# A change to a kernel

A Trainium2 kernel in Tile for eight cores. Each change is traced through the code before it is run; then its result is given, and at the end why.

## The inputs

From the reference program:

~~~python
D_MODEL = 2048
BATCH = 1
SEQ = 256
DEPTH = 2
N_MIXERS = 2
HGRN_EXPAND = 128
HGRN_HEADS = D_MODEL // HGRN_EXPAND
HGRN_F_DIM = HGRN_HEADS * HGRN_EXPAND
HGRN_I_DIM = D_MODEL
HGRN_HEAD_I = HGRN_I_DIM // HGRN_HEADS
CHUNK = 64
CONV_WIDTH = 3
D_FF = 5632
EPS = 1e-6
N_HGRN = (DEPTH + 1) // 2
N_SC = DEPTH // 2
kernel_name = "hgrn2_shortconv_interleaved_trunk"
_drawn_inputs = setup_float32
def setup_float32(seed: int = 0) -> dict:
    key = jax.random.key(0)
    ks = jax.random.split(key, 16)
    f32 = jnp.float32
    def w(k, shape, fan_in):
        return jax.random.normal(k, shape, f32) * (fan_in ** -0.5)
    def gain(k, shape):
        return 1.0 + 0.02 * jax.random.normal(k, shape, f32)
    return {
        "x": jax.random.normal(ks[0], (BATCH, SEQ, D_MODEL), f32),
        "norm_mix": gain(ks[1], (DEPTH, D_MODEL)),
        "norm_ffn": gain(ks[2], (DEPTH, D_MODEL)),
        "hgrn_w_in": w(ks[3], (N_HGRN, D_MODEL, 2 * HGRN_F_DIM + 2 * HGRN_I_DIM), D_MODEL),
        "hgrn_lb_table": 0.1 * jax.random.normal(ks[4], (DEPTH + 1, HGRN_F_DIM), f32),
        "hgrn_out_norm": gain(ks[5], (N_HGRN, HGRN_I_DIM)),
        "hgrn_w_out": w(ks[6], (N_HGRN, HGRN_I_DIM, D_MODEL), HGRN_I_DIM),
        "sc_w_in": w(ks[7], (N_SC, D_MODEL, 3 * D_MODEL), D_MODEL),
        "sc_conv": w(ks[8], (N_SC, CONV_WIDTH, D_MODEL), CONV_WIDTH),
        "sc_w_out": w(ks[9], (N_SC, D_MODEL, D_MODEL), D_MODEL),
        "ffn_w_up": w(ks[10], (DEPTH, D_MODEL, 2 * D_FF), D_MODEL),
        "ffn_conv": w(ks[11], (DEPTH, CONV_WIDTH, 2 * D_FF), CONV_WIDTH),
        "ffn_w_down": w(ks[12], (DEPTH, D_FF, D_MODEL), D_FF),
        "final_norm": gain(ks[13], (D_MODEL,)),
    }
def setup_float32(seed=0):
    import zlib
    import numpy as np
    out = dict(_drawn_inputs(seed))
    spreads = {}
    factors = {'hgrn_lb_table': 7.612, 'hgrn_out_norm': 3.49, 'final_norm': 7.726, 'norm_ffn': 5.137}
    for name, (base, spread) in spreads.items():
        noise = np.random.default_rng([zlib.crc32(name.encode()), seed]).standard_normal(out[name].shape)
        drawn = base * np.exp(spread * noise) if base else spread * noise
        out[name] = __import__('jax').numpy.asarray(drawn.astype(out[name].dtype))
    for name, factor in factors.items():
        out[name] = (out[name] * factor).astype(out[name].dtype)
    return out
def setup_inputs():
    return {k: jnp.asarray(v).astype(jnp.bfloat16) for k, v in setup_float32(0).items()}
~~~

## The kernel

This version passes the check below. Parts that the changes do not touch are left out, as marked.

~~~python
import numpy as np
import ml_dtypes
from concourse import bass, mybir
A = mybir.AluOpType
F = mybir.ActivationFunctionType
X = mybir.AxisListType.X
BF = mybir.dt.bfloat16
F32 = mybir.dt.float32
ALL = ("core_a", "core_b", "hbm")
LEVELS = (64, 32, 16, 8)
EPS = 1e-6
FMIN = 2.0e-9
WARM = 7
DEPTH_Q = 3
def input_shard_spec():
    return {
        "hgrn_lb_table": (None, ALL),
        "hgrn_out_norm": (None, ALL),
        "hgrn_w_out": (None, None, ALL),
        "sc_conv": (None, None, ALL),
        "sc_w_out": (None, None, ALL),
        "norm_ffn": (None, ALL),
# ... lines 23 to 25 left out
def _constants():
    t = np.arange(128)
    T, U = t[:, None], t[None, :]
    def pre(m):
        return ((T <= U) & (T // m == U // m)).astype(np.float32)
    def suf(m):
        return ((T > U) & (T // m == U // m)).astype(np.float32)
# ... lines 33 to 44 left out
def kernel(tc, ins, outs):
    nc = tc.nc
    te, ve, se, ge, sy = nc.tensor, nc.vector, nc.scalar, nc.gpsimd, nc.sync
# ... lines 48 to 50 left out
    NCC = const_np.shape[1]
# ... lines 52 to 56 left out
    ):
        def T(shape, dt, name, bufs=1):
            return sb.tile(shape, dt, name=name, tag=name, bufs=bufs)
        def W(shape, name, off):
            return wp.tile(shape, BF, name=name, offset=off)
# ... lines 62 to 68 left out
        def E(shape, dt, name, alias=None):
            off = cursor["e"] if alias is None else late[alias][0]
            if alias is None:
                cursor["e"] += nbytes(shape, dt)
            late[name] = (off,)
            return ov.tile(shape, dt, name=name, offset=off)
        def L(shape, dt, name, bufs=1):
            b = nbytes(shape, dt)
            if ("L", name) not in late:
                late["L", name] = [cursor["l"], 0]
                cursor["l"] += b * bufs
            st = late["L", name]
            off = st[0] + (st[1] % bufs) * b
            st[1] += 1
            return ov.tile(shape, dt, name=f"{name}_{st[1]}", offset=off)
        def acc(name):
            return pp.tile([128, 512], F32, name=name, tag="acc", bufs=6)
        def sm(name, dt=F32):
            return pp.tile([128, 512 if dt == F32 else 1024], dt, name=name, tag="sm", bufs=2)
        recv = {}
        for h in range(2):
# ... lines 90 to 92 left out
            recv["a2a", h] = T([128, 8, 256], BF, f"rv_a{h}")
        ident = T([128, 128], BF, "ident")
        ident32 = T([128, 128], F32, "ident32")
        cst = E([128, NCC], BF, "cst")
        ones = T([128, 1], BF, "ones")
        mhalf = T([128, 1], F32, "mhalf")
        evr = T([22, 128], BF, "evr")
        ev = T([128, 22], F32, "ev")
        lvr = T([82, 128], BF, "lvr")
        lv = T([128, 82], F32, "lv")
        hres = T([128, 2, 256], F32, "hres")
        queue = []
        def ld(dst, src):
            i = sy.dma_start(out=dst, in_=src)
            if len(queue) >= 22:
                tc.add_manual_dep(
                    i.ins, queue[-DEPTH_Q].ins.name,
                    mybir.DependencyInfo(mybir.DependencyClass.Sync, mybir.DependencyReason.DATA),
                    reason="keep the load queue short",
                )
            queue.append(i)
        groups = [list(range(8))]
        all_recv = [t[:] for t in recv.values()]
        with tc.manual_schedule(), tc.collective(replica_groups=groups, shared_outs=all_recv, sems=16) as cc:
            slot = [0]
            def send(dst, src, a2a=False):
                s = cc.sems[slot[0]]
                slot[0] += 1
                if a2a:
                    inc = cc.remote_dma_broadcast_einops(dst[:], src[:], remote_sem=s, rearrange="R p S f -> S p R f")
                else:
                    inc = cc.remote_dma_broadcast_einops(dst[:], src[:], remote_sem=s, repeat="R p f -> S p R f")
                cc.wait_inc(s, inc, acquire=[dst[:]])
            xin = E([128, 2, 2048], BF, "xin")
            for c in range(2):
                sy.dma_start(out=xin[:, 0, c * 1024:(c + 1) * 1024], in_=ins["x"][0, 0:128, c * 1024:(c + 1) * 1024])
            se.dma_start(out=ident[:], in_=ident_d[:])
            se.dma_start(out=evr[0:16, :], in_=ins["norm_mix"][0, :].rearrange("(r p) -> r p", p=128))
            se.dma_start(out=evr[16:22, :], in_=ins["hgrn_lb_table"][:, :].rearrange("k (r p) -> (k r) p", p=128))
            for c in range(2):
                sy.dma_start(out=xin[:, 1, c * 1024:(c + 1) * 1024], in_=ins["x"][0, 128:256, c * 1024:(c + 1) * 1024])
            pid = sy.partition_id()
            wi = ins["hgrn_w_in"][0].rearrange("(k p) n -> p k n", p=128)
            wparts = {}
            for n, (nm, off) in enumerate((("q", 0), ("f", 1), ("v", 2), ("g", 3))):
                wt = W([128, 16, 256], "w_" + nm, 8192 * n)
                wparts[nm] = wt
                for k0 in range(0, 16, 4):
                    ld(wt[:, k0:k0 + 4, :], wi[:, k0:k0 + 4, bass.ds(pid * 256 + 2048 * off, 256)])
                if nm == "f":
                    ld(cst[:], const_d[:])
            wout = W([128, 16, 256], "w_out", 32768)
            for k0 in range(0, 16, 4):
                ld(wout[:, k0:k0 + 4, :], ins["hgrn_w_out"][0].rearrange("(k p) n -> p k n", p=128)[:, k0:k0 + 4, :])
            xo = T([128, 2, 256], BF, "xo")
            ld(xo[:], ins["x"][0].rearrange("(h t) f -> t h f", t=128)[:, :, bass.ds(pid * 256, 256)])
            def rows(r0, n, src):
                ge.dma_start(out=lvr[r0:r0 + n, :], in_=src)
            def late_rows():
                gpid = ge.partition_id()
                rows(0, 2, ins["hgrn_out_norm"][0, :].rearrange("(r p) -> r p", p=128))
                rows(2, 4, ins["norm_ffn"][:, :].rearrange("k (r p) -> (k r) p", p=128))
                rows(6, 2, ins["norm_mix"][1, bass.ds(gpid * 256, 256)].rearrange("(r p) -> r p", p=128))
                rows(8, 2, ins["final_norm"][:].rearrange("(r p) -> r p", p=128))
                rows(10, 6, ins["sc_conv"][0].rearrange("k (r p) -> (k r) p", p=128))
                for l in range(2):
                    b = 16 + 33 * l
                    fc = ins["ffn_conv"][l]
                    for k in range(3):
                        rows(b + 5 * k, 5, fc[k, bass.ds(gpid * 704, 640)].rearrange("(r p) -> r p", p=128))
                        rows(b + 15 + 5 * k, 5, fc[k, bass.ds(gpid * 704 + 5632, 640)].rearrange("(r p) -> r p", p=128))
                    ge.dma_start(out=lvr[b + 30:b + 33, 0:64], in_=fc[:, bass.ds(gpid * 704 + 640, 64)])
                    ge.dma_start(out=lvr[b + 30:b + 33, 64:128], in_=fc[:, bass.ds(gpid * 704 + 6272, 64)])
            warm = E([128, 512], BF, "warm")
            ve.memset(warm[:], 0.0)
            pw = acc("pw")
            for _ in range(WARM):
                te.matmul(pw[:], warm[:, 0:128], warm[:], start=True, stop=True)
            ve.memset(ones[:], 1.0)
            ve.memset(mhalf[:], -0.5)
            ksz = [E([128, 4, 2, 128], BF, f"ks{h}") for h in range(2)]
            for h in range(2):
                ve.memset(ksz[h][:], 0.0)
            ve.tensor_copy(out=ident32[:], in_=ident[:])
            xT = E([128, 16, 256], BF, "xT")
            ssx = T([128, 2], F32, "ssx")
            sq_junk = E([128, 2048], BF, "sq_junk")
            for h in range(2):
                for b in range(4):
                    px = pp.tile([128, 4, 128], BF, name="px", tag="acc", bufs=6)
                    for j in range(4):
                        te.transpose(px[:, j, :], xin[:, h, (4 * b + j) * 128:(4 * b + j + 1) * 128], ident[:])
                    if h == 0 and b == 0:
                        pev = sm("pev", BF)
                        te.transpose(pev[:, 0:22], evr[:, :], ident[0:22, 0:22])
                        ve.tensor_copy(out=ev[:], in_=pev[:, 0:22])
                    hs = slice(h * 128, (h + 1) * 128)
                    if (h, b) in ((0, 1), (0, 3), (1, 2)):
                        for j in range(4):
                            se.activation(out=xT[:, 4 * b + j, hs], in_=px[:, j, :], func=F.Copy, scale=ev[:, 4 * b + j:4 * b + j + 1])
                    else:
                        ve.tensor_tensor(
                            out=xT[:, 4 * b:4 * b + 4, hs], in0=px[:],
                            in1=ev[:, 4 * b:4 * b + 4].unsqueeze(2).to_broadcast([128, 4, 128]), op=A.mult,
                        )
                if h == 1:
                    for hh in range(2):
                        se.activation(out=sq_junk[:], in_=xin[:, hh, :], func=F.Square, accum_out=ssx[:, hh:hh + 1])
            def rs_from(ss, name, width=1):
                ms = T([128, width], F32, name + "_ms", 2)
                ve.tensor_scalar(out=ms[:], in0=ss, scalar1=1.0 / 2048, scalar2=EPS, op0=A.mult, op1=A.add)
                r = T([128, width], F32, name + "_rs", 2)
                ge.tensor_tensor(out=r[:], in0=ms[:], in1=mhalf[:, 0:1].to_broadcast([128, width]), op=A.pow)
                return r
            def bcast_rs(col, dst):
                p = sm("pb")
                te.matmul(p[:, 0:128], col.to_broadcast([128, 128]), ident32[:], start=True, stop=True)
                se.activation(out=dst, in_=p[:, 0:128], func=F.Copy)
            lbt = T([128, 3, 2], F32, "lbt")
            lbm = T([128, 2], F32, "lbm")
            e3 = ev[:, 16:22].rearrange("p (k r) -> p k r", r=2)
            ve.tensor_tensor(out=lbm[:], in0=e3[:, 0, :], in1=e3[:, 1, :], op=A.max)
            ve.tensor_tensor(out=lbm[:], in0=lbm[:], in1=e3[:, 2, :], op=A.max)
            ve.tensor_tensor(out=lbt[:], in0=e3, in1=lbm[:].unsqueeze(1).to_broadcast([128, 3, 2]), op=A.subtract)
            se.activation(out=lbt[:], in_=lbt[:], func=F.Exp)
            ve.tensor_tensor(out=lbm[:], in0=lbt[:, 0, :], in1=lbt[:, 1, :], op=A.add)
            ve.tensor_tensor(out=lbm[:], in0=lbm[:], in1=lbt[:, 2, :], op=A.add)
            lb = T([128, 2], F32, "lb")
            ve.reciprocal(out=lbm[:], in_=lbm[:])
            ve.tensor_tensor(out=lb[:], in0=lbt[:, 0, :], in1=lbm[:], op=A.mult)
            rsx = rs_from(ssx[:], "rsx", 2)
            late_rows()
            rsxB = E([128, 256], F32, "rsxB")
            pq = [acc("pq0"), acc("pq1")]
            for k in range(16):
                for j in range(2):
                    te.matmul(pq[j][:, 0:256], wparts["q"][:, k, j * 128:(j + 1) * 128], xT[:, k, :], start=k == 0, stop=k == 15)
            plb = sm("plb")
            for j in range(2):
                te.matmul(plb[:, j * 128:(j + 1) * 128], lb[:, j:j + 1].to_broadcast([128, 128]), ident32[:], start=True, stop=True)
            lbB = E([128, 256], F32, "lbB")
            c1B = E([128, 256], F32, "c1B")
            ve.tensor_scalar(out=lbB[:], in0=plb[:, 0:256], scalar1=FMIN, scalar2=None, op0=A.max)
            ve.tensor_scalar(out=c1B[:], in0=plb[:, 0:256], scalar1=-1.0, scalar2=1.0, op0=A.mult, op1=A.add)
            for h in range(2):
                bcast_rs(rsx[:, h:h + 1], rsxB[:, h * 128:(h + 1) * 128])
            pf = [acc("pf0"), acc("pf1")]
            for k in range(16):
                for h in range(2):
                    te.matmul(pf[h][:, 0:256], xT[:, k, h * 128:(h + 1) * 128], wparts["f"][:, k, :], start=k == 0, stop=k == 15)
            qr = E([128, 2, 256], F32, "qr", "sq_junk")
            sgq = E([128, 2, 256], F32, "sgq")
            qa = E([128, 2, 256], BF, "qa")
            for j in range(2):
                ve.tensor_tensor(out=qr[:, j, :], in0=pq[j][:, 0:256], in1=rsxB[:], op=A.mult)
            se.activation(out=sgq[:], in_=qr[:], func=F.Sigmoid)
            ve.scalar_tensor_tensor(out=qa[:], in0=qr[:], scalar=128.0 ** -0.5, in1=sgq[:], op0=A.mult, op1=A.mult)
            sf = [E([128, 256], F32, f"sf{h}") for h in range(2)]
            for h in range(2):
                se.activation(out=sf[h][:], in_=pf[h][:, 0:256], func=F.Sigmoid, scale=rsx[:, h:h + 1])
            hi, lo, kT, lg = [], [], [], []
            for h in range(2):
                ve.tensor_tensor(out=sf[h][:], in0=sf[h][:], in1=c1B[:], op=A.mult)
                ve.tensor_tensor(out=sf[h][:], in0=sf[h][:], in1=lbB[:], op=A.add)
                lg.append(E([128, 256], F32, f"lg{h}"))
                se.activation(out=lg[h][:], in_=sf[h][:], func=F.Ln)
                kT.append(E([128, 256], BF, f"kT{h}"))
                ve.tensor_scalar(out=kT[h][:], in0=sf[h][:], scalar1=-1.0, scalar2=1.0, op0=A.mult, op1=A.add)
                hi.append(E([128, 256], BF, f"hi{h}"))
                lo.append(E([128, 256], BF, f"lo{h}"))
                ve.tensor_copy(out=hi[h][:], in_=lg[h][:])
                ve.tensor_tensor(out=lo[h][:], in0=lg[h][:], in1=hi[h][:], op=A.subtract)
            pv = [acc("pv0"), acc("pv1")]
            for k in range(16):
                for h in range(2):
                    te.matmul(pv[h][:, 0:256], xT[:, k, h * 128:(h + 1) * 128], wparts["v"][:, k, :], start=k == 0, stop=k == 15)
            va = [E([128, 256], BF, f"va{h}") for h in range(2)]
            for h in range(2):
                se.activation(out=va[h][:], in_=pv[h][:, 0:256], func=F.Copy, scale=rsx[:, h:h + 1])
            NB = 512
            elv = [E([128, 2, 512], BF, f"elv{h}") for h in range(2)]
# ... lines 274 to 307 left out
            def g_proj(h):
                for j in range(2):
                    for k in range(16):
                        te.matmul(pg[h][:, j * 128:(j + 1) * 128], wparts["g"][:, k, j * 128:(j + 1) * 128],
                                  xT[:, k, h * 128:(h + 1) * 128], start=k == 0, stop=k == 15)
            gr = E([128, 2, 256], F32, "gr", "sq_junk")
            sgg = E([128, 2, 256], BF, "sgg")
            def col(i):
                return lv[:, i:i + 1]
            MK = NB + 384
# ... lines 318 to 323 left out
            def mults(h):
                qh = qa[:, :, h * 128:(h + 1) * 128]
                for li, m in enumerate(LEVELS):
                    o = li * 128
                    ve.tensor_tensor(
                        out=qs[h][:, li].rearrange("p h (b m) -> p h b m", m=m),
                        in0=qh.rearrange("p h (b two m) -> p h b two m", two=2, m=m)[:, :, :, 1, :],
                        in1=elv[h][:, :, o:o + 64].rearrange("p h (b m) -> p h b m", m=m), op=A.mult)
                    ve.tensor_tensor(
                        out=ksz[h][:, li].rearrange("p h (b two m) -> p h b two m", two=2, m=m)[:, :, :, 0, :],
                        in0=kk[h][:].rearrange("p h (b two m) -> p h b two m", two=2, m=m)[:, :, :, 0, :],
                        in1=elv[h][:, :, o + 64:o + 128].rearrange("p h (b m) -> p h b m", m=m), op=A.mult)
                ve.tensor_tensor(out=qb[h][:], in0=qh, in1=eq[h][:], op=A.mult)
                ve.tensor_tensor(out=kb[h][:], in0=kk[h][:], in1=ek[h][:], op=A.mult)
                if h == 0:
                    ve.tensor_tensor(out=kw[:], in0=kT[0][:], in1=ksuf[:], op=A.mult)
                else:
                    ve.tensor_tensor(out=qpre[:], in0=qh, in1=epre[:], op=A.mult)
            def amat(h):
                for j in range(2):
                    pa = acc("pa")
                    for li in range(4):
                        te.matmul(pa[:, li * 64:(li + 1) * 64], ksz[h][:, li, j, :], qs[h][:, li, j, :], start=True, stop=True)
                    te.matmul(pa[:, 256:384], kb[h][:, j, :], qb[h][:, j, :], start=True, stop=True)
                    ve.tensor_tensor(out=at[h][:, j, :], in0=pa[:, 0:384], in1=cst[:, MK:MK + 384], op=A.mult)
                if h == 0:
                    pst = sm("pst")
                    for j in range(2):
                        te.matmul(pst[:, j * 128:(j + 1) * 128], kw[:, j * 128:(j + 1) * 128], va[0][:, j * 128:(j + 1) * 128], start=True, stop=True)
                    se.activation(out=sbf[:], in_=pst[:, 0:256].rearrange("p (j v) -> p j v", j=2), func=F.Copy)
            def msg_tile():
                return T([128, 258], BF, "msg", 4)
            def stat(sqt, msg):
                p = sm("pstat")
                for j in range(2):
                    te.matmul(p[:, j:j + 1], sqt[:, j, :], ones[:], start=True, stop=True)
                ve.tensor_copy(out=msg[:, 256:258], in_=p[:, 0:2])
            def omat(h):
                po = acc("po")
                for j in range(2):
                    v_ = va[h][:, j * 128:(j + 1) * 128]
                    oj = po[:, j * 128:(j + 1) * 128]
                    te.matmul(oj, v_, at[h][:, j, 256:384], start=True, stop=False)
                    if h == 1:
                        te.matmul(oj, sbf[:, j, :], qpre[:, j, :], start=False, stop=False)
                    for li, m in enumerate(LEVELS):
                        te.matmul(oj.rearrange("p (b two m) -> p b two m", two=2, m=m)[:, :, 1, :], v_,
                                  at[h][:, j, li * 64:(li + 1) * 64].rearrange("p (b m) -> p b m", m=m),
                                  start=False, stop=li == 3)
                msg = msg_tile()
                sqt = T([128, 2, 128], BF, "sqt", 2)
                pov = po[:, 0:256].rearrange("p (j t) -> p j t", j=2)
                se.activation(out=sqt[:], in_=pov, func=F.Square)
                for j in range(2):
                    ve.scalar_tensor_tensor(out=msg[:, j * 128:(j + 1) * 128], in0=po[:, j * 128:(j + 1) * 128],
                                            scalar=col(j), in1=sgg[:, j, h * 128:(h + 1) * 128], op0=A.mult, op1=A.mult)
                stat(sqt, msg)
                send(recv["o", h], msg)
            plv = sm("plv", BF)
            te.transpose(plv[:, 0:82], lvr[:, :], ident[0:82, 0:82])
            ve.tensor_copy(out=lv[:], in_=plv[:, 0:82])
            def gate(h):
                hs = slice(h * 128, (h + 1) * 128)
                ve.tensor_tensor(out=gr[:, :, hs], in0=pg[h][:, 0:256].rearrange("p (j t) -> p j t", j=2),
                                 in1=rsxB[:, hs].unsqueeze(1).to_broadcast([128, 2, 128]), op=A.mult)
                se.activation(out=sgg[:, :, hs], in_=gr[:, :, hs], func=F.Silu)
            g_proj(0)
            mults(0)
            amat(0)
            gate(0)
            g_proj(1)
            omat(0)
            mults(1)
            amat(1)
            gate(1)
            omat(1)
            us = L([128, 11, 258], F32, "us")
            wrem = L([128, 2048], BF, "wrem")
            act = [L([128, 6, 128], BF, f"act{h}") for h in range(2)]
            us2 = L([128, 2, 258], F32, "us2")
            for h in range(2):
                ve.memset(act[h][64:128, 5, :], 0.0)
            ve.memset(wrem[64:128, :], 0.0)
            ve.memset(us[:, :, 0:2], 0.0)
            ve.memset(us2[:, :, 0:2], 0.0)
            rsB = {}
            def recv_rs(key, h, want_sq=False):
                st = recv[key, h][:, :, 256:258]
                ss = T([128, 1], F32, "ss", 2)
                ve.tensor_reduce(out=ss[:], in_=st, axis=mybir.AxisListType.XY, op=A.add)
                return rs_from(ss[:], "rs")
            def bcast_new(r):
                t = T([128, 128], F32, "rsBt", 4)
                bcast_rs(r[:, 0:1], t[:])
                return t
            def push_h(h, c0, key):
                hv = hres[:, :, h * 128:(h + 1) * 128]
                sqt = T([128, 2, 128], BF, "sqt", 2)
                se.activation(out=sqt[:], in_=hv, func=F.Square)
                msg = msg_tile()
                for j in range(2):
                    ve.tensor_scalar(out=msg[:, j * 128:(j + 1) * 128], in0=hres[:, j, h * 128:(h + 1) * 128],
                                     scalar1=col(c0 + j), scalar2=None, op0=A.mult)
                def finish():
                    stat(sqt, msg)
                    send(recv[key, h], msg)
                return finish
            def out_proj(wt, key, h, hooks={}):
                p = acc("pout")
                for i in range(32):
# ... lines 434 to 436 left out
                    te.matmul(p[:, j * 128:(j + 1) * 128], wt[:, k, j * 128:(j + 1) * 128],
                              recv[key, h][:, k // 2, (k % 2) * 128:(k % 2) * 128 + 128], start=k == 0, stop=k == 15)
                return p
            pxo = sm("pxo", BF)
            for h in range(2):
                for j in range(2):
                    te.transpose(pxo[:, (h * 2 + j) * 128:(h * 2 + j + 1) * 128], xo[:, h, j * 128:(j + 1) * 128], ident[:])
            ve.tensor_copy(out=hres[:].rearrange("p j (h t) -> p h j t", h=2),
                           in_=pxo[:, 0:512].rearrange("p (h j t) -> p h j t", h=2, j=2))
            def load_up(l):
                wt = W([128, 16, 1472], f"w_up{l}", 47104)
                src = ins["ffn_w_up"][l].rearrange("(k p) n -> p k n", p=128)
                for c0, cn, kk_ in ((0, 256, 4), (256, 448, 2)):
                    for k0 in range(0, 16, kk_):
                        ld(wt[:, k0:k0 + kk_, c0:c0 + cn], src[:, k0:k0 + kk_, bass.ds(pid * 704 + c0, cn)])
                        ld(wt[:, k0:k0 + kk_, 768 + c0:768 + c0 + cn], src[:, k0:k0 + kk_, bass.ds(pid * 704 + 5632 + c0, cn)])
                return wt
            def load_down(l):
                wt = W([128, 5, 2048], f"w_dn{l}", 0)
                src = ins["ffn_w_down"][l]
                for k in range(5):
                    for c in range(2):
                        ld(wt[:, k, c * 1024:(c + 1) * 1024], src[k * 128:(k + 1) * 128, c * 1024:(c + 1) * 1024])
                ld(wrem[0:64, :], src[640:704, :])
                return wt
            def ffn_up_pair(l, wt, h, key, p, rbs):
                cb = 16 + 33 * l
                nb = 2 if p < 5 else 1
# ... lines 465 to 501 left out
            def ffn_down(wt, h):
                m = L([128, 8, 256], BF, "am", 2)
                for b in range(4):
                    ps = acc("pdn")
                    for jj in range(4):
                        j = 4 * b + jj
                        for k in range(6):
                            lw = wt[:, k, j * 128:(j + 1) * 128] if k < 5 else wrem[:, j * 128:(j + 1) * 128]
                            te.matmul(ps[:, jj * 128:(jj + 1) * 128], lw, act[h][:, k, :], start=k == 0, stop=k == 5)
                    dst = m[:, 2 * b:2 * b + 2, :]
                    src = ps[:].rearrange("p (s f) -> p s f", s=2)
                    if b % 2 == 0:
                        ve.tensor_copy(out=dst, in_=src)
                    else:
                        se.activation(out=dst, in_=src, func=F.Copy)
                    yield b
                send(recv["a2a", h], m, a2a=True)
            def reduce_a2a(h):
                r = recv["a2a", h]
                s1 = L([128, 4, 256], BF, "s1", 2)
                s2 = L([128, 2, 256], F32, "s2", 2)
                hv = hres[:, :, h * 128:(h + 1) * 128]
                ve.tensor_tensor(out=s1[:], in0=r[:, 0:4, :], in1=r[:, 4:8, :], op=A.add)
                ve.tensor_tensor(out=s2[:], in0=s1[:, 0:2, :], in1=s1[:, 2:4, :], op=A.add)
                for q in range(2):
                    ve.tensor_tensor(out=hv, in0=hv, in1=s2[:, q, :].rearrange("p (j t) -> p j t", j=2), op=A.add)
            def rem_copy(wt):
                ve.tensor_copy(out=wt[:, :, 704:768], in_=wt[:, :, 1408:1472])
            def add_mix(p, h, rb):
                pv_ = p[:, 0:256].rearrange("p (j t) -> p j t", j=2)
                hv = hres[:, :, h * 128:(h + 1) * 128]
                if rb is not None:
                    tmp = L([128, 2, 128], F32, "mixt", 2)
                    ve.tensor_tensor(out=tmp[:], in0=pv_, in1=rb[:].unsqueeze(1).to_broadcast([128, 2, 128]), op=A.mult)
                    pv_ = tmp[:]
                ve.tensor_tensor(out=hv, in0=hv, in1=pv_, op=A.add)
            wup0 = load_up(0)
            def mixer_out(wt, scaled, c0):
                fin = None
                for h in range(2):
                    r = recv_rs("o", h) if scaled else None
                    box = []
                    hooks = {}
                    if scaled:
                        hooks[20 if h == 0 else 16] = lambda r=r, box=box: box.append(bcast_new(r))
                    if fin is not None:
                        hooks[26] = fin
                    p = out_proj(wt, "o", h, hooks)
                    add_mix(p, h, box[0] if scaled else None)
                    fin = push_h(h, c0, "h")
                fin()
            mixer_out(wout, True, 2)
            wdn0 = load_down(0)
            scw = W([128, 16, 768], "w_sc", 20480)
            ssrc = ins["sc_w_in"][0].rearrange("(k p) n -> p k n", p=128)
            for part in (1, 2, 0):
                for k0 in range(0, 16, 4):
                    ld(scw[:, k0:k0 + 4, part * 256:(part + 1) * 256], ssrc[:, k0:k0 + 4, bass.ds(pid * 256 + part * 2048, 256)])
            sco = W([128, 16, 256], "w_sco", 94208)
            for k0 in range(0, 16, 4):
                ld(sco[:, k0:k0 + 4, :], ins["sc_w_out"][0].rearrange("(k p) n -> p k n", p=128)[:, k0:k0 + 4, :])
            def ffn(l, wup, wdn, after_a, last):
                rbs = {}
                pend = []
                def up(h, p):
                    if (h, p) == (0, 2):
                        rem_copy(wup)
                    rest = ffn_up_pair(l, wup, h, "h", p, rbs)
                    flush()
                    pend.append(rest)
                def flush():
                    while pend:
                        pend.pop(0)()
                for p in range(6):
                    up(0, p)
                up(1, 0)
                for b in ffn_down(wdn, 0):
                    if b == 0:
                        flush()
                steps = after_a()
                for p in range(1, 6):
                    up(1, p)
                    if p >= 3:
                        next(steps, None)
                flush()
                for b in ffn_down(wdn, 1):
# ... lines 588 to 600 left out
            def sc_in(h, key, hooks={}):
# ... lines 602 to 604 left out
                c = L([128, 2, 128], F32, "cvs", 2)
                msg = msg_tile()
                ve.memset(msg[:, 256:258], 0.0)
                t0 = 2 + h * 128
                rb = None
                ps = {part: acc("psc") for part in (1, 2, 0)}
                for part, j in ((1, 0), (2, 0), (1, 1), (2, 1), (0, 0), (0, 1)):
                    js = slice(j * 128, (j + 1) * 128)
                    if (part, j) in hooks:
                        hooks[part, j]()
                    for k in range(16):
                        te.matmul(ps[part][:, js], scw[:, k, part * 256 + j * 128:part * 256 + (j + 1) * 128],
                                  recv[key, h][:, k // 2, (k % 2) * 128:(k % 2) * 128 + 128], start=k == 0, stop=k == 15)
                    if part == 2 and rb is None:
                        rb = bcast_new(r)
                        ve.tensor_tensor(out=rb2[:], in0=rb[:], in1=rb[:], op=A.mult)
                    if part == 2:
                        u = us2[:, j, :]
                        w = [col(10 + 2 * k + j) for k in range(3)]
                        ve.tensor_tensor(out=gcs[:, j, :], in0=ps[1][:, js], in1=rb2[:], op=A.mult)
                        ve.tensor_tensor(out=u[:, t0:t0 + 128], in0=gcs[:, j, :], in1=ps[2][:, js], op=A.mult)
                        se.activation(out=c[:, j, :], in_=u[:, t0:t0 + 128], func=F.Copy, scale=w[2])
                        for d in (1, 2):
                            ve.scalar_tensor_tensor(out=c[:, j, :], in0=u[:, t0 - d:t0 - d + 128], scalar=w[2 - d],
                                                    in1=c[:, j, :], op0=A.mult, op1=A.add)
                        ve.tensor_tensor(out=c[:, j, :], in0=c[:, j, :], in1=rb[:], op=A.mult)
                    if part == 0:
                        ve.tensor_tensor(out=msg[:, js], in0=c[:, j, :], in1=ps[0][:, js], op=A.mult)
                send(recv["o", h], msg)
            box = []
            def red_b():
                reduce_a2a(1)
                box.append(push_h(1, 6, "h2"))
            sc_in(0, "h2", {(1, 1): red_b, (0, 1): lambda: box[0]()})
            sc_in(1, "h2")
# ... lines 640 to 683 left out
~~~

## The check

Each version is built for the chip and then run in the instruction-level simulator with its race detector on. The run must end, and the outputs must be finite and agree with the reference within bounds. A version can fail by a data race, a semaphore race, a deadlock, NaN or inf, wrong values, a read of memory that it has not written, or a refusal by the build. The simulator fills memory that was never written with NaN and refuses most reads of bytes that still belong to an earlier tile. Tile gives a tile its slot at its first write; tiles of one tag take their slots in the order in which the code first writes them, while other ready work may be reordered; a deadlock over slots is found when the kernel is built.

## Change 1, to the kernel above

~~~diff
--- before.py
+++ after.py
@@ -126,8 +126,8 @@
             xin = E([128, 2, 2048], BF, "xin")
             for c in range(2):
                 sy.dma_start(out=xin[:, 0, c * 1024:(c + 1) * 1024], in_=ins["x"][0, 0:128, c * 1024:(c + 1) * 1024])
+            se.dma_start(out=evr[0:16, :], in_=ins["norm_mix"][0, :].rearrange("(r p) -> r p", p=128))
             se.dma_start(out=ident[:], in_=ident_d[:])
-            se.dma_start(out=evr[0:16, :], in_=ins["norm_mix"][0, :].rearrange("(r p) -> r p", p=128))
             se.dma_start(out=evr[16:22, :], in_=ins["hgrn_lb_table"][:, :].rearrange("k (r p) -> (k r) p", p=128))
             for c in range(2):
                 sy.dma_start(out=xin[:, 1, c * 1024:(c + 1) * 1024], in_=ins["x"][0, 128:256, c * 1024:(c + 1) * 1024])
@@ -139,7 +139,7 @@
                 wparts[nm] = wt
                 for k0 in range(0, 16, 4):
                     ld(wt[:, k0:k0 + 4, :], wi[:, k0:k0 + 4, bass.ds(pid * 256 + 2048 * off, 256)])
-                if nm == "f":
+                if nm == "v":
                     ld(cst[:], const_d[:])
             wout = W([128, 16, 256], "w_out", 32768)
             for k0 in range(0, 16, 4):
@@ -148,21 +148,22 @@
             ld(xo[:], ins["x"][0].rearrange("(h t) f -> t h f", t=128)[:, :, bass.ds(pid * 256, 256)])
             def rows(r0, n, src):
                 ge.dma_start(out=lvr[r0:r0 + n, :], in_=src)
-            def late_rows():
-                gpid = ge.partition_id()
-                rows(0, 2, ins["hgrn_out_norm"][0, :].rearrange("(r p) -> r p", p=128))
-                rows(2, 4, ins["norm_ffn"][:, :].rearrange("k (r p) -> (k r) p", p=128))
-                rows(6, 2, ins["norm_mix"][1, bass.ds(gpid * 256, 256)].rearrange("(r p) -> r p", p=128))
-                rows(8, 2, ins["final_norm"][:].rearrange("(r p) -> r p", p=128))
-                rows(10, 6, ins["sc_conv"][0].rearrange("k (r p) -> (k r) p", p=128))
-                for l in range(2):
-                    b = 16 + 33 * l
-                    fc = ins["ffn_conv"][l]
-                    for k in range(3):
-                        rows(b + 5 * k, 5, fc[k, bass.ds(gpid * 704, 640)].rearrange("(r p) -> r p", p=128))
-                        rows(b + 15 + 5 * k, 5, fc[k, bass.ds(gpid * 704 + 5632, 640)].rearrange("(r p) -> r p", p=128))
-                    ge.dma_start(out=lvr[b + 30:b + 33, 0:64], in_=fc[:, bass.ds(gpid * 704 + 640, 64)])
-                    ge.dma_start(out=lvr[b + 30:b + 33, 64:128], in_=fc[:, bass.ds(gpid * 704 + 6272, 64)])
+            def late_rows(part, gpid):
+                if part == 0:
+                    rows(0, 2, ins["hgrn_out_norm"][0, :].rearrange("(r p) -> r p", p=128))
+                    rows(2, 4, ins["norm_ffn"][:, :].rearrange("k (r p) -> (k r) p", p=128))
+                    rows(6, 2, ins["norm_mix"][1, bass.ds(gpid * 256, 256)].rearrange("(r p) -> r p", p=128))
+                    rows(8, 2, ins["final_norm"][:].rearrange("(r p) -> r p", p=128))
+                    rows(10, 6, ins["sc_conv"][0].rearrange("k (r p) -> (k r) p", p=128))
+                    return
+                l = part - 1
+                b = 16 + 33 * l
+                fc = ins["ffn_conv"][l]
+                for k in range(3):
+                    rows(b + 5 * k, 5, fc[k, bass.ds(gpid * 704, 640)].rearrange("(r p) -> r p", p=128))
+                    rows(b + 15 + 5 * k, 5, fc[k, bass.ds(gpid * 704 + 5632, 640)].rearrange("(r p) -> r p", p=128))
+                ge.dma_start(out=lvr[b + 30:b + 33, 0:64], in_=fc[:, bass.ds(gpid * 704 + 640, 64)])
+                ge.dma_start(out=lvr[b + 30:b + 33, 64:128], in_=fc[:, bass.ds(gpid * 704 + 6272, 64)])
             warm = E([128, 512], BF, "warm")
             ve.memset(warm[:], 0.0)
             pw = acc("pw")
@@ -173,6 +174,8 @@
             ksz = [E([128, 4, 2, 128], BF, f"ks{h}") for h in range(2)]
             for h in range(2):
                 ve.memset(ksz[h][:], 0.0)
+            gpid = ge.partition_id()
+            late_rows(0, gpid)
             ve.tensor_copy(out=ident32[:], in_=ident[:])
             xT = E([128, 16, 256], BF, "xT")
             ssx = T([128, 2], F32, "ssx")
@@ -195,9 +198,6 @@
                             out=xT[:, 4 * b:4 * b + 4, hs], in0=px[:],
                             in1=ev[:, 4 * b:4 * b + 4].unsqueeze(2).to_broadcast([128, 4, 128]), op=A.mult,
                         )
-                if h == 1:
-                    for hh in range(2):
-                        se.activation(out=sq_junk[:], in_=xin[:, hh, :], func=F.Square, accum_out=ssx[:, hh:hh + 1])
             def rs_from(ss, name, width=1):
                 ms = T([128, width], F32, name + "_ms", 2)
                 ve.tensor_scalar(out=ms[:], in0=ss, scalar1=1.0 / 2048, scalar2=EPS, op0=A.mult, op1=A.add)
@@ -211,57 +211,65 @@
             lbt = T([128, 3, 2], F32, "lbt")
             lbm = T([128, 2], F32, "lbm")
             e3 = ev[:, 16:22].rearrange("p (k r) -> p k r", r=2)
-            ve.tensor_tensor(out=lbm[:], in0=e3[:, 0, :], in1=e3[:, 1, :], op=A.max)
-            ve.tensor_tensor(out=lbm[:], in0=lbm[:], in1=e3[:, 2, :], op=A.max)
-            ve.tensor_tensor(out=lbt[:], in0=e3, in1=lbm[:].unsqueeze(1).to_broadcast([128, 3, 2]), op=A.subtract)
+            ge.tensor_tensor(out=lbm[:], in0=e3[:, 0, :], in1=e3[:, 1, :], op=A.max)
+            ge.tensor_tensor(out=lbm[:], in0=lbm[:], in1=e3[:, 2, :], op=A.max)
+            ge.tensor_tensor(out=lbt[:], in0=e3, in1=lbm[:].unsqueeze(1).to_broadcast([128, 3, 2]), op=A.subtract)
             se.activation(out=lbt[:], in_=lbt[:], func=F.Exp)
-            ve.tensor_tensor(out=lbm[:], in0=lbt[:, 0, :], in1=lbt[:, 1, :], op=A.add)
-            ve.tensor_tensor(out=lbm[:], in0=lbm[:], in1=lbt[:, 2, :], op=A.add)
+            ge.tensor_tensor(out=lbm[:], in0=lbt[:, 0, :], in1=lbt[:, 1, :], op=A.add)
+            ge.tensor_tensor(out=lbm[:], in0=lbm[:], in1=lbt[:, 2, :], op=A.add)
             lb = T([128, 2], F32, "lb")
-            ve.reciprocal(out=lbm[:], in_=lbm[:])
-            ve.tensor_tensor(out=lb[:], in0=lbt[:, 0, :], in1=lbm[:], op=A.mult)
+            ge.tensor_tensor(out=lb[:], in0=lbt[:, 0, :], in1=lbm[:], op=A.divide)
+            late_rows(1, gpid)
+            for h in range(2):
+                se.activation(out=sq_junk[:], in_=xin[:, h, :], func=F.Square, accum_out=ssx[:, h:h + 1])
             rsx = rs_from(ssx[:], "rsx", 2)
-            late_rows()
             rsxB = E([128, 256], F32, "rsxB")
+            late_rows(2, gpid)
             pq = [acc("pq0"), acc("pq1")]
-            for k in range(16):
-                for j in range(2):
-                    te.matmul(pq[j][:, 0:256], wparts["q"][:, k, j * 128:(j + 1) * 128], xT[:, k, :], start=k == 0, stop=k == 15)
-            plb = sm("plb")
-            for j in range(2):
-                te.matmul(plb[:, j * 128:(j + 1) * 128], lb[:, j:j + 1].to_broadcast([128, 128]), ident32[:], start=True, stop=True)
-            lbB = E([128, 256], F32, "lbB")
-            c1B = E([128, 256], F32, "c1B")
-            ve.tensor_scalar(out=lbB[:], in0=plb[:, 0:256], scalar1=FMIN, scalar2=None, op0=A.max)
-            ve.tensor_scalar(out=c1B[:], in0=plb[:, 0:256], scalar1=-1.0, scalar2=1.0, op0=A.mult, op1=A.add)
-            for h in range(2):
-                bcast_rs(rsx[:, h:h + 1], rsxB[:, h * 128:(h + 1) * 128])
+            for h in range(2):
+                for k in range(16):
+                    for j in range(2):
+                        te.matmul(pq[h][:, j * 128:(j + 1) * 128], wparts["q"][:, k, j * 128:(j + 1) * 128],
+                                  xT[:, k, h * 128:(h + 1) * 128], start=k == 0 and j == 0, stop=k == 15)
             pf = [acc("pf0"), acc("pf1")]
             for k in range(16):
+                if k == 8:
+                    plb = sm("plb")
+                    for j in range(2):
+                        te.matmul(plb[:, j * 128:(j + 1) * 128], lb[:, j:j + 1].to_broadcast([128, 128]), ident32[:], start=True, stop=True)
+                    lbB = E([128, 256], F32, "lbB")
+                    c1B = E([128, 256], F32, "c1B")
+                    ve.tensor_scalar(out=lbB[:], in0=plb[:, 0:256], scalar1=FMIN, scalar2=None, op0=A.max)
+                    ve.tensor_scalar(out=c1B[:], in0=plb[:, 0:256], scalar1=-1.0, scalar2=1.0, op0=A.mult, op1=A.add)
                 for h in range(2):
                     te.matmul(pf[h][:, 0:256], xT[:, k, h * 128:(h + 1) * 128], wparts["f"][:, k, :], start=k == 0, stop=k == 15)
+            for h in range(2):
+                bcast_rs(rsx[:, h:h + 1], rsxB[:, h * 128:(h + 1) * 128])
             qr = E([128, 2, 256], F32, "qr", "sq_junk")
             sgq = E([128, 2, 256], F32, "sgq")
             qa = E([128, 2, 256], BF, "qa")
-            for j in range(2):
-                ve.tensor_tensor(out=qr[:, j, :], in0=pq[j][:, 0:256], in1=rsxB[:], op=A.mult)
+            sf = [E([128, 256], F32, f"sf{h}") for h in range(2)]
+            for h in range(2):
+                se.activation(out=sf[h][:], in_=pf[h][:, 0:256], func=F.Sigmoid, scale=rsx[:, h:h + 1])
+            for h in range(2):
+                hs = slice(h * 128, (h + 1) * 128)
+                ve.tensor_tensor(out=qr[:, :, hs], in0=pq[h][:, 0:256].rearrange("p (j t) -> p j t", j=2),
+                                 in1=rsxB[:, hs].unsqueeze(1).to_broadcast([128, 2, 128]), op=A.mult)
             se.activation(out=sgq[:], in_=qr[:], func=F.Sigmoid)
-            ve.scalar_tensor_tensor(out=qa[:], in0=qr[:], scalar=128.0 ** -0.5, in1=sgq[:], op0=A.mult, op1=A.mult)
-            sf = [E([128, 256], F32, f"sf{h}") for h in range(2)]
-            for h in range(2):
-                se.activation(out=sf[h][:], in_=pf[h][:, 0:256], func=F.Sigmoid, scale=rsx[:, h:h + 1])
-            hi, lo, kT, lg = [], [], [], []
+            hi = [E([128, 256], BF, f"hi{h}") for h in range(2)]
+            lo = [E([128, 256], BF, f"lo{h}") for h in range(2)]
+            kT = [E([128, 256], BF, f"kT{h}") for h in range(2)]
+            lg = [E([128, 256], F32, f"lg{h}") for h in range(2)]
             for h in range(2):
                 ve.tensor_tensor(out=sf[h][:], in0=sf[h][:], in1=c1B[:], op=A.mult)
                 ve.tensor_tensor(out=sf[h][:], in0=sf[h][:], in1=lbB[:], op=A.add)
-                lg.append(E([128, 256], F32, f"lg{h}"))
                 se.activation(out=lg[h][:], in_=sf[h][:], func=F.Ln)
-                kT.append(E([128, 256], BF, f"kT{h}"))
+            for h in range(2):
                 ve.tensor_scalar(out=kT[h][:], in0=sf[h][:], scalar1=-1.0, scalar2=1.0, op0=A.mult, op1=A.add)
-                hi.append(E([128, 256], BF, f"hi{h}"))
-                lo.append(E([128, 256], BF, f"lo{h}"))
+            for h in range(2):
                 ve.tensor_copy(out=hi[h][:], in_=lg[h][:])
                 ve.tensor_tensor(out=lo[h][:], in0=lg[h][:], in1=hi[h][:], op=A.subtract)
+            ve.scalar_tensor_tensor(out=qa[:], in0=qr[:], scalar=128.0 ** -0.5, in1=sgq[:], op0=A.mult, op1=A.mult)
             pv = [acc("pv0"), acc("pv1")]
             for k in range(16):
                 for h in range(2):
@@ -379,9 +387,6 @@
                                             scalar=col(j), in1=sgg[:, j, h * 128:(h + 1) * 128], op0=A.mult, op1=A.mult)
                 stat(sqt, msg)
                 send(recv["o", h], msg)
-            plv = sm("plv", BF)
-            te.transpose(plv[:, 0:82], lvr[:, :], ident[0:82, 0:82])
-            ve.tensor_copy(out=lv[:], in_=plv[:, 0:82])
             def gate(h):
                 hs = slice(h * 128, (h + 1) * 128)
                 ve.tensor_tensor(out=gr[:, :, hs], in0=pg[h][:, 0:256].rearrange("p (j t) -> p j t", j=2),
@@ -392,6 +397,9 @@
             amat(0)
             gate(0)
             g_proj(1)
+            plv = sm("plv", BF)
+            te.transpose(plv[:, 0:82], lvr[:, :], ident[0:82, 0:82])
+            ve.tensor_copy(out=lv[:], in_=plv[:, 0:82])
             omat(0)
             mults(1)
             amat(1)
@@ -401,11 +409,12 @@
             wrem = L([128, 2048], BF, "wrem")
             act = [L([128, 6, 128], BF, f"act{h}") for h in range(2)]
             us2 = L([128, 2, 258], F32, "us2")
-            for h in range(2):
-                ve.memset(act[h][64:128, 5, :], 0.0)
-            ve.memset(wrem[64:128, :], 0.0)
-            ve.memset(us[:, :, 0:2], 0.0)
-            ve.memset(us2[:, :, 0:2], 0.0)
+            def late_zeros():
+                for h in range(2):
+                    ge.memset(act[h][64:128, 5, :], 0.0)
+                ge.memset(wrem[64:128, :], 0.0)
+                ge.memset(us[:, :, 0:2], 0.0)
+                ge.memset(us2[:, :, 0:2], 0.0)
             rsB = {}
             def recv_rs(key, h, want_sq=False):
                 st = recv[key, h][:, :, 256:258]
@@ -437,12 +446,6 @@
                     te.matmul(p[:, j * 128:(j + 1) * 128], wt[:, k, j * 128:(j + 1) * 128],
                               recv[key, h][:, k // 2, (k % 2) * 128:(k % 2) * 128 + 128], start=k == 0, stop=k == 15)
                 return p
-            pxo = sm("pxo", BF)
-            for h in range(2):
-                for j in range(2):
-                    te.transpose(pxo[:, (h * 2 + j) * 128:(h * 2 + j + 1) * 128], xo[:, h, j * 128:(j + 1) * 128], ident[:])
-            ve.tensor_copy(out=hres[:].rearrange("p j (h t) -> p h j t", h=2),
-                           in_=pxo[:, 0:512].rearrange("p (h j t) -> p h j t", h=2, j=2))
             def load_up(l):
                 wt = W([128, 16, 1472], f"w_up{l}", 47104)
                 src = ins["ffn_w_up"][l].rearrange("(k p) n -> p k n", p=128)
@@ -510,21 +513,22 @@
                             te.matmul(ps[:, jj * 128:(jj + 1) * 128], lw, act[h][:, k, :], start=k == 0, stop=k == 5)
                     dst = m[:, 2 * b:2 * b + 2, :]
                     src = ps[:].rearrange("p (s f) -> p s f", s=2)
-                    if b % 2 == 0:
+                    if b % 2 == 0 and h == 1:
                         ve.tensor_copy(out=dst, in_=src)
                     else:
                         se.activation(out=dst, in_=src, func=F.Copy)
                     yield b
                 send(recv["a2a", h], m, a2a=True)
             def reduce_a2a(h):
+                eng = ge if h == 0 else ve
                 r = recv["a2a", h]
                 s1 = L([128, 4, 256], BF, "s1", 2)
                 s2 = L([128, 2, 256], F32, "s2", 2)
                 hv = hres[:, :, h * 128:(h + 1) * 128]
-                ve.tensor_tensor(out=s1[:], in0=r[:, 0:4, :], in1=r[:, 4:8, :], op=A.add)
-                ve.tensor_tensor(out=s2[:], in0=s1[:, 0:2, :], in1=s1[:, 2:4, :], op=A.add)
+                eng.tensor_tensor(out=s1[:], in0=r[:, 0:4, :], in1=r[:, 4:8, :], op=A.add)
+                eng.tensor_tensor(out=s2[:], in0=s1[:, 0:2, :], in1=s1[:, 2:4, :], op=A.add)
                 for q in range(2):
-                    ve.tensor_tensor(out=hv, in0=hv, in1=s2[:, q, :].rearrange("p (j t) -> p j t", j=2), op=A.add)
+                    eng.tensor_tensor(out=hv, in0=hv, in1=s2[:, q, :].rearrange("p (j t) -> p j t", j=2), op=A.add)
             def rem_copy(wt):
                 ve.tensor_copy(out=wt[:, :, 704:768], in_=wt[:, :, 1408:1472])
             def add_mix(p, h, rb):
@@ -550,7 +554,14 @@
                     add_mix(p, h, box[0] if scaled else None)
                     fin = push_h(h, c0, "h")
                 fin()
+            pxo = sm("pxo", BF)
+            for h in range(2):
+                for j in range(2):
+                    te.transpose(pxo[:, (h * 2 + j) * 128:(h * 2 + j + 1) * 128], xo[:, h, j * 128:(j + 1) * 128], ident[:])
+            ve.tensor_copy(out=hres[:].rearrange("p j (h t) -> p h j t", h=2),
+                           in_=pxo[:, 0:512].rearrange("p (h j t) -> p h j t", h=2, j=2))
             mixer_out(wout, True, 2)
+            late_zeros()
             wdn0 = load_down(0)
             scw = W([128, 16, 768], "w_sc", 20480)
             ssrc = ins["sc_w_in"][0].rearrange("(k p) n -> p k n", p=128)
@@ -574,10 +585,13 @@
                         pend.pop(0)()
                 for p in range(6):
                     up(0, p)
+                    if p == 3:
+                        rbs[1] = bcast_new(recv_rs("h", 1))
+                flush()
                 up(1, 0)
+                flush()
                 for b in ffn_down(wdn, 0):
-                    if b == 0:
-                        flush()
+                    pass
                 steps = after_a()
                 for p in range(1, 6):
                     up(1, p)
@@ -607,13 +621,15 @@
                 ve.memset(msg[:, 256:258], 0.0)
                 t0 = 2 + h * 128
                 rb = None
-                ps = {part: acc("psc") for part in (1, 2, 0)}
+                pa0, pa1, pb0, pb1 = acc("psc"), acc("psc"), acc("psc"), acc("psc")
+                ps = {(1, 0): pa0[:, 0:128], (2, 0): pa0[:, 128:256], (1, 1): pa1[:, 0:128], (2, 1): pa1[:, 128:256],
+                      (0, 0): pb0[:, 0:128], (0, 1): pb1[:, 0:128]}
                 for part, j in ((1, 0), (2, 0), (1, 1), (2, 1), (0, 0), (0, 1)):
                     js = slice(j * 128, (j + 1) * 128)
                     if (part, j) in hooks:
                         hooks[part, j]()
                     for k in range(16):
-                        te.matmul(ps[part][:, js], scw[:, k, part * 256 + j * 128:part * 256 + (j + 1) * 128],
+                        te.matmul(ps[part, j], scw[:, k, part * 256 + j * 128:part * 256 + (j + 1) * 128],
                                   recv[key, h][:, k // 2, (k % 2) * 128:(k % 2) * 128 + 128], start=k == 0, stop=k == 15)
                     if part == 2 and rb is None:
                         rb = bcast_new(r)
@@ -621,15 +637,15 @@
                     if part == 2:
                         u = us2[:, j, :]
                         w = [col(10 + 2 * k + j) for k in range(3)]
-                        ve.tensor_tensor(out=gcs[:, j, :], in0=ps[1][:, js], in1=rb2[:], op=A.mult)
-                        ve.tensor_tensor(out=u[:, t0:t0 + 128], in0=gcs[:, j, :], in1=ps[2][:, js], op=A.mult)
+                        ve.tensor_tensor(out=gcs[:, j, :], in0=ps[1, j], in1=rb2[:], op=A.mult)
+                        ve.tensor_tensor(out=u[:, t0:t0 + 128], in0=gcs[:, j, :], in1=ps[2, j], op=A.mult)
                         se.activation(out=c[:, j, :], in_=u[:, t0:t0 + 128], func=F.Copy, scale=w[2])
                         for d in (1, 2):
                             ve.scalar_tensor_tensor(out=c[:, j, :], in0=u[:, t0 - d:t0 - d + 128], scalar=w[2 - d],
                                                     in1=c[:, j, :], op0=A.mult, op1=A.add)
                         ve.tensor_tensor(out=c[:, j, :], in0=c[:, j, :], in1=rb[:], op=A.mult)
                     if part == 0:
-                        ve.tensor_tensor(out=msg[:, js], in0=c[:, j, :], in1=ps[0][:, js], op=A.mult)
+                        ve.tensor_tensor(out=msg[:, js], in0=c[:, j, :], in1=ps[0, j], op=A.mult)
                 send(recv["o", h], msg)
             box = []
             def red_b():
~~~

### Trace

1. The diff, hunk by hunk.
 - The `evr[0:16]` load goes ahead of `ident` on the ScalarE queue.
 - The `cst` load moves from behind `w_f` to behind `w_v`.
 - `late_rows` becomes three parts sharing one `gpid`; it writes `lvr`.
 - Part 0 is issued before the `ident32` copy.
 - The Square pass over `xin` into `sq_junk`/`ssx` moves below the `lb` work.
 - The `lb` chain goes to `ge`, with `A.divide` for reciprocal and multiply.
 - `pq` is indexed by token half, with one `start` per bank. `plb` goes inside the `pf` loop at k=8, and the `rsxB` broadcasts go after it.
 - `qr`, `sf`, `hi`, `lo`, `kT`, `lg` and `qa` are reordered.
 - The `plv` transpose moves to just before `omat(0)`.
 - The zero memsets become `late_zeros` on `ge`, called after `mixer_out`.
 - `pxo`/`hres` moves to just before `mixer_out`.
 - `ffn_down(.., 0)` evacuates by ScalarE only; `reduce_a2a(0)` runs on `ge`.
 - `rbs[1]` is made after `up(0, 3)`, and `flush` calls move.
 - `sc_in` uses four `acc` tiles instead of three.

2. Early loads. `pev` transposes `evr[:, :]` with `ident[0:22, 0:22]`; both are whole-tile dependencies on three loads, whichever was issued first. `cst` is now queue entry 12 (q 0–3, f 4–7, v 8–11). The manual dependence starts at 22 entries and points three back, so it only points backward. The printed readers of `cst` are the masks in `amat`, long after; `decay` is left out, and `cst` is in any case loaded in program order before it. Closed.

3. Does `lvr` still get all 82 rows before `plv`? Part 0 covers 0–1, 2–5, 6–7, 8–9, 10–15. Part 1 has b=16: rows 16–30, 31–45, 46–48 in two column halves. Part 2 has b=49: 49–63, 64–78, 79–81. All 82 are written before the transpose in program order. Who reads `lv` before its new place? Between the old and new positions stand `g_proj(0)`, `mults(0)`, `amat(0)`, `gate(0)` and `g_proj(1)`; none calls `col`. The first reader is `scalar=col(j)` in `omat(0)`, after the copy. Closed.

4. The `lb` chain. `e3` is a view of `ev`, an SBUF tile, and `lbm`, `lbt`, `lb` are fp32 SBUF, so the PSUM ban on GpSimd is not touched. Every operand stays on its own partition, so the Trainium skill's warning about one Q7 core reading another core's partitions does not bite. `divide` on `ge` is an arithmetic op beside the `pow` already used there; the skill names no bar. The value exp0/sum is the same quotient, and the denominator is at least 1 because the maximum was subtracted. `FMIN` still clamps below.

5. Can `sq_junk`'s move upset `qr`, which sits at its offset? The Squares write it, `ssx` feeds `ms`, then `rsx`, then `rsxB`, and only then is `qr` written. The `gr` write in `gate(0)` comes after `qa` has read `qr`. Same order of owners as before.

6. `pq` accumulation. For h=0: k=0,j=0 has `start=True` and writes columns 0–127; k=0,j=1 has `start=False` on columns 128–255. Does j=1 add onto old data left by a `px` tile in that bank? The Trainium skill on PSUM states that `first_mm` clears the bits of the whole 2 KiB bank over the written quadrants. M is 128, so all four quadrants clear; j=1,k=0 finds clear bits and overwrites. At k=7 both add; at k=15 both end, with no second `start`. h=1 is in another bank. This is the first of the two idioms the skill lists, with disjoint columns. The read `"p (j t) -> p j t"` pairs columns j*128+t with `qr[:, j, hs]`, which matches.

7. `plb` amid `pf`: its `start=True` lands in an `sm` bank, so the open `pf` groups keep their bits. Slots: `acc` holds `pq0, pq1, pf0, pf1` and then `pv0, pv1`, six. `sm` order is `pev, plb, pb, pb`. The second `pb` needs `plb`'s slot, which VectorE frees by `lbB` and `c1B`, placed before any VectorE instruction that needs `rsxB`. `plb` needs `lb` from `ge`, which needs Exp on ScalarE, which sits behind only the `xT` work. No circle.

8. Reordered gates: ScalarE runs the two `rsxB` copies, `sf`, then `sgq` after `qr`, then `lg`. VectorE runs `qr`, the `sf` updates, `kT`, `hi`, `lo`, `qa`. Each operand precedes its reader. The `E` allocations are the same set in another order, so the total is unchanged.

9. `late_zeros`: are `act`, `wrem`, `us`, `us2` read before it? `mixer_out` touches `mixt`, `hres`, messages and receives, none of these. `load_down(0)`, which writes `wrem[0:64]`, follows it, as does `ffn`; `us2` is read only in `sc_in`. The memsets are SBUF on `ge`, at partition 64 for two of them. The overlay bytes belonged to `E` tiles whose printed users are all before it.

10. `hres`: the new place follows `load_up(0)` and precedes `mixer_out`; its first reader is `add_mix`. Only function definitions and weight loads were jumped over.

11. `reduce_a2a(0)` on `ge`: `r`, `s1`, `s2` and `hv` are SBUF, with the same dtypes. The `ve` half for h=1 is disjoint columns of `hres`. `send` for that half is issued when `ffn_down`'s generator is exhausted, which `pass` still does, before `after_a()`. So `ge` waits only for messages already sent by every core at that point of the program.

12. `rbs[1]` after `up(0, 3)`: is `recv["h", 1]` there? `mixer_out` ends with `fin()`, which sends h=1 before `ffn` starts in layer 0. For layer 1 the call is in left-out lines, though the unscaled branch of the same function ends likewise. `ffn_up_pair` is left out; whether it tests for `rbs[h]` or makes it again is not shown, and a second making would repeat the same value. `rsBt` has four slots, and the tile was already wanted one pair later.

13. Flushes: `rest` of (0,5) now runs before `up(1, 0)`, and `rest` of (1,0) before `ffn_down(wdn, 0)`. `act[0]` is complete for the reader `act[h][:, k, :]` with h=0.

14. `sc_in`: `pa0` holds (1,0) at 0–127 and (2,0) at 128–255. The second `start` clears bits of a finished group, not data. VectorE reads both after (2,0) ends, while the PE goes to `pa1`. `pb0` and `pb1` are separate banks. First writes are in order pa0, pa1, pb0, pb1; four of six slots, and two calls make eight. In the second call reuse waits on `msg` writes already queued on VectorE. All six keys of `ps` are defined. The `red_b` hook takes no `acc`, and `box[0]` takes `sm`.

15. Weighing: no fault follows from a printed line. The riskiest new access is the `start=False` first matmul of `pq[h]` at j=1, closed by the bank-wide clear of `start=k == 0 and j == 0`. Left over is doubt about the left-out `ffn_up_pair` and the layer 1 call. The forecast is a pass.

Verdict before the run: it passes the check (chance of passing: 84 in 100).

### Result

The version was refused by the build.

~~~text
AssertionError: tensor_tensor on nc.gpsimd: max with in0 dt.float32, in1 dt.float32 and out dt.float32 has no Pool-engine datapath: with a floating-point out the Pool engine runs only pow, or add, subtract and mult on floating-point inputs (neuron-cc: NCC_IBIR766 "the Pool engine only supports pow/add/subtract/mult for float TensorTensor", or NCC_IXCG966 / NCC_IXCG083 when in0 is a 32- or 64-bit integer); use nc.vector.tensor_tensor
~~~

## Trying a fix

The message refuses a GpSimd `tensor_tensor` whose op is max with in0, in1 and out all float32: for a floating-point out that engine runs only pow, add, subtract and mult. `ev` and `lbm` are float32, and change 1 moved both `op=A.max` lines of the `lb` chain from `ve` to `ge`; the first, `in0=e3[:, 0, :], in1=e3[:, 1, :]`, sets the refusal off. Its line `ge.tensor_tensor(out=lb[:], ..., op=A.divide)` makes the same slip, since divide is not among the four, and would be refused next. A repair has to put the two maxima and the division on an engine that has them or rewrite them, while the subtraction and sums may stay on `ge`. VectorE's `reciprocal` followed by a `ge` mult replaces the division. The adds in `reduce_a2a(0)` are on the permitted list.

~~~diff
--- before.py
+++ after.py
@@ -212,6 +212,6 @@
             lbm = T([128, 2], F32, "lbm")
             e3 = ev[:, 16:22].rearrange("p (k r) -> p k r", r=2)
-            ge.tensor_tensor(out=lbm[:], in0=e3[:, 0, :], in1=e3[:, 1, :], op=A.max)
-            ge.tensor_tensor(out=lbm[:], in0=lbm[:], in1=e3[:, 2, :], op=A.max)
+            ve.tensor_tensor(out=lbm[:], in0=e3[:, 0, :], in1=e3[:, 1, :], op=A.max)
+            ve.tensor_tensor(out=lbm[:], in0=lbm[:], in1=e3[:, 2, :], op=A.max)
             ge.tensor_tensor(out=lbt[:], in0=e3, in1=lbm[:].unsqueeze(1).to_broadcast([128, 3, 2]), op=A.subtract)
             se.activation(out=lbt[:], in_=lbt[:], func=F.Exp)
@@ -219,5 +219,6 @@
             ge.tensor_tensor(out=lbm[:], in0=lbm[:], in1=lbt[:, 2, :], op=A.add)
             lb = T([128, 2], F32, "lb")
-            ge.tensor_tensor(out=lb[:], in0=lbt[:, 0, :], in1=lbm[:], op=A.divide)
+            ve.reciprocal(out=lbm[:], in_=lbm[:])
+            ge.tensor_tensor(out=lb[:], in0=lbt[:, 0, :], in1=lbm[:], op=A.mult)
             late_rows(1, gpid)
             for h in range(2):
~~~

Every printed float `tensor_tensor` on `ge` is now pow, add, subtract or mult, so this refusal should be gone. The chain crosses from `ve` to `ge`, ScalarE, `ge`, `ve` and `ge` through SBUF tiles, for which Tile makes the waits; each wait points back in the code, so no circle arises, and no tile is added. The quotient is again the passing version's reciprocal and product. What remains is a fault that the early refusal hid, likeliest around the left-out `ffn_up_pair`; a pass is still expected. Chance of passing: 82 in 100.

The patched version stopped with an error in the simulator.

~~~text
concourse.bass_interp.WorkerFailure: Worker process crashed during simulation: 1 (exit code 1), 2 (exit code 1), 3 (exit code 1), 4 (exit code 1), 5 (exit code 1), 6 (exit code 1), 7 (exit code 1), 8 (exit code 1)
Worker 1 raised RuntimeError: I-321: start=False matmul into pq0_288 outside an open accumulation group in that PSUM bank (none started, already stopped, or the data belongs to another group): missing start=True?
(The other workers' errors are in this exception's `raised`, and on stderr.)
~~~

### A second try, on top of the first

The first fault is gone: the build accepts the version, and another fault that it hid now shows. The simulator refuses a `start=False` matmul into `pq0_288` with no open group of its own in that bank. Change 1's loop alternates j inside k, with `start=k == 0 and j == 0` and `stop=k == 15` for both j. So j=1 never starts a group: its first matmul enters columns 128 to 255 under the group that j=0 opened on 0 to 127. At k=15 the stop of j=0 also comes before the last matmul of j=1. The message does not say which of the two it met. A repair can give each half one unbroken group; the order of `g_proj`, j outside k with `start=k == 0`, removes both. `sc_in` already finishes (1, 0) before (2, 0) starts.

~~~diff
--- before.py
+++ after.py
@@ -229,8 +229,8 @@
             pq = [acc("pq0"), acc("pq1")]
             for h in range(2):
-                for k in range(16):
-                    for j in range(2):
+                for j in range(2):
+                    for k in range(16):
                         te.matmul(pq[h][:, j * 128:(j + 1) * 128], wparts["q"][:, k, j * 128:(j + 1) * 128],
-                                  xT[:, k, h * 128:(h + 1) * 128], start=k == 0 and j == 0, stop=k == 15)
+                                  xT[:, k, h * 128:(h + 1) * 128], start=k == 0, stop=k == 15)
             pf = [acc("pf0"), acc("pf1")]
             for k in range(16):
~~~

Each `pq` bank now takes 16 matmuls on columns 0 to 127, closes, then takes 16 on columns 128 to 255. The second start clears bits of a finished group and leaves its data, as in `g_proj`, which the passing version runs. The products and the sum order over k are unchanged, and slots are untouched. The run stopped early, so the later moves, such as `late_zeros`, `reduce_a2a(0)` on `ge` and the left-out `ffn_up_pair`, are still unproved; a pass is more likely than not. Chance of passing: 84 in 100.

The patched version passed the check.

The run confirms both repairs together, in the simulator and not on a chip. They cure the faults for the check. By the reasoning of step 6, the `pq` flags of change 1 alone would give right sums on a chip, so the second repair answers the check's rule on groups; the first answers a refusal by the build. The second keeps `pq` split by token half and each output's order over k, but gives up working on both j halves as each part of `w_q` arrives. `A.max` and the reciprocal go back to VectorE. That `A.divide` would be refused next was not run alone. No other printed line needs the repair.

## Why change 1 failed

The build's message supplies the rule: a Pool `tensor_tensor` with a floating-point output runs only `pow`, `add`, `subtract` and `mult`. Before the change the maxima and the reciprocal stood on `ve`. The second rule comes from the simulator: a `start=False` matmul must not fall outside an open accumulation group in that PSUM bank. Before the change, `pq[0]` and `pq[1]` each held one group over columns 0 to 255, so alternating j never mixed two groups in a bank.

On a chip. The build refuses this version, so no program exists and nothing reaches a chip.

The trace in hindsight. Step 4 went wrong. It checked the memory of the operands, the partitions and the value of the quotient, but of the operations it weighed only `divide`, called "an arithmetic op beside the `pow` already used there". `op=A.max` on `ge` was not tested for legality at all.

The diff showed the risk. The seven `ve` lines of the `lb` chain became six on `ge`, among them `A.max` and `A.divide`, which no printed `ge` line of the passing kernel used; `pow` in `rs_from` was the only printed `tensor_tensor` on that engine. It still took knowledge of the builder's rule to know that they are barred.

Step 6 reasoned soundly about the chip's written-bits: the bank-wide clear lets j=1 overwrite. It then took that as enough for the check, whose simulator also follows which group is open and whose data a column holds. The sign to look for was the stop of j=0 at k=15, which comes before the last `start=False` matmul of j=1 in the same bank. `omat` opens each 128-column half with `start=True` before it adds to parts of it, and `g_proj` finishes one j before the next.

Step 15's "no fault follows from a printed line" was false on both counts. It did name the `pq` start flag as the riskiest access, but called it closed. Step 11's adds on `ge` hold, as the patched version shows.

Three smaller points did not decide the result. Step 9 counts two memsets at partition 64: two printed lines start there, but the loop over `act[h]` makes them three memsets. Step 12's "already wanted one pair later" rests on left-out lines; in the printed order the first pair of h=1 comes three pairs after (0, 3). Step 14 names the `msg` writes for the reuse in the second call of `sc_in`; if the six slots are taken in turn, that call reuses those of `pa0` and `pa1`, whose last readers are the writes of `gcs` and `u`.

To carry over. When elementwise work moves from VectorE to the Pool engine, check each op with its dtypes against what that engine runs: for a floating-point `tensor_tensor` output, only `pow`, `add`, `subtract` and `mult`, so `max` and `divide` must be kept off it or rewritten. When accumulations come to share a PSUM bank on the same partitions, giving each its own start and finishing it before the next begins is a safe order; look for a stop that leaves a later `start=False` matmul outside an open group, because the check follows groups as well as written-bits.
